# A change to a kernel

A Trainium2 kernel in Tile for eight cores. Each change is traced through the code before it is run; then its result is given, and at the end why.

## The inputs

From the reference program:

~~~python
D_MODEL = 1024
BATCH = 1
SEQ = 512
DEPTH = 2
GRID_W = 64
N_MIXERS = 2
NA_HEADS = 16
NA_HEAD_DIM = D_MODEL // NA_HEADS
NA_ROWS_MAX = 8
NA_KW = 16
NA_QB = 16
NA_KC = NA_QB + NA_KW
NEG_INF = -1e30
RW_HEAD = 64
RW_HEADS = D_MODEL // RW_HEAD
RW_DECAY_LORA = max(32, int(round(1.8 * D_MODEL ** 0.5 / 32)) * 32)
RW_ICLR_LORA = max(32, int(round(1.8 * D_MODEL ** 0.5 / 32)) * 32)
RW_GATE_LORA = max(32, int(round(0.6 * D_MODEL ** 0.8 / 32)) * 32)
RW_GN_EPS = 64e-5
D_FF = 2816
LN_EPS = 1e-5
DN_ALPHA = (2 * DEPTH) ** 0.25
DN_BETA = (8 * DEPTH) ** -0.25
kernel_name = "hybrid_natten_rwkv7_macaron_deepnorm"
_drawn_inputs = setup_float32
def setup_float32(seed: int = 0) -> dict:
    key = jax.random.key(0)
    ks = iter(jax.random.split(key, 32))
    D, F = D_MODEL, D_FF
    n_a = (DEPTH + 1) // 2
    n_b = DEPTH // 2
    nrm = lambda shape, s: jax.random.normal(next(ks), shape, jnp.float32) * s
    return {
        'x': nrm((BATCH, SEQ, D), 1.0),
        'ffn_w_in': nrm((DEPTH, 2, D, 2 * F), D ** -0.5),
        'ffn_w_out': nrm((DEPTH, 2, F, D), F ** -0.5 * DN_BETA),
        'ln_g': 1.0 + nrm((DEPTH, 3, D), 0.02),
        'ln_b': nrm((DEPTH, 3, D), 0.02),
        'na_w_qkv': nrm((n_a, D, 3 * D), D ** -0.5),
        'na_b_qkv': nrm((n_a, 3 * D), 0.02),
        'na_rpb': nrm((n_a, NA_HEADS, 2 * NA_ROWS_MAX - 1, 2 * NA_KW - 1), 0.02),
        'na_w_o': nrm((n_a, D, D), D ** -0.5 * DN_BETA),
        'na_b_o': nrm((n_a, D), 0.02),
        'rw_mix': jax.random.uniform(next(ks), (n_b, 6, D), jnp.float32),
        'rw_w_rkv': nrm((n_b, 3, D, D), D ** -0.5),
        'rw_w0': jax.random.uniform(next(ks), (n_b, 2, D), jnp.float32, -6.0, 0.0),
        'rw_w1': nrm((n_b, 2, D, RW_DECAY_LORA), D ** -0.5),
        'rw_w2': nrm((n_b, 2, RW_DECAY_LORA, D), 0.5 * RW_DECAY_LORA ** -0.5),
        'rw_a0': nrm((n_b, 2, D), 0.1),
        'rw_a1': nrm((n_b, 2, D, RW_ICLR_LORA), D ** -0.5),
        'rw_a2': nrm((n_b, 2, RW_ICLR_LORA, D), 0.5 * RW_ICLR_LORA ** -0.5),
        'rw_g1': nrm((n_b, D, RW_GATE_LORA), D ** -0.5),
        'rw_g2': nrm((n_b, RW_GATE_LORA, D), RW_GATE_LORA ** -0.5),
        'rw_k_k': 0.85 + nrm((n_b, D), 0.02),
        'rw_k_a': 1.0 + nrm((n_b, D), 0.02),
        'rw_r_k': nrm((n_b, RW_HEADS, RW_HEAD), 0.1),
        'rw_lnx_g': 1.0 + nrm((n_b, D), 0.02),
        'rw_lnx_b': nrm((n_b, D), 0.02),
        'rw_w_out': nrm((n_b, D, D), D ** -0.5 * DN_BETA),
    }
def setup_float32(seed=0):
    import zlib
    import numpy as np
    out = dict(_drawn_inputs(seed))
    spreads = {}
    factors = {'na_b_qkv': 6.971,
     'na_rpb': 33.338,
     'na_b_o': 3.519,
     'rw_w1': 8.0,
     'rw_w2': 8.0,
     'rw_a0': 7.185,
     'rw_k_k': 64.0,
     'rw_k_a': 8.0,
     'rw_lnx_g': 28.653,
     'rw_lnx_b': 27.211}
    for name, (base, spread) in spreads.items():
        noise = np.random.default_rng([zlib.crc32(name.encode()), seed]).standard_normal(out[name].shape)
        drawn = base * np.exp(spread * noise) if base else spread * noise
        out[name] = __import__('jax').numpy.asarray(drawn.astype(out[name].dtype))
    for name, factor in factors.items():
        out[name] = (out[name] * factor).astype(out[name].dtype)
    return out
def setup_inputs():
    return {k: jnp.asarray(v).astype(jnp.bfloat16) for k, v in setup_float32(0).items()}
~~~

## The kernel

This version passes the check below. Parts that the changes do not touch are left out, as marked.

~~~python
import math
from concourse import mybir
import concourse.bass as bass
BF = mybir.dt.bfloat16
F32 = mybir.dt.float32
ACT = mybir.ActivationFunctionType
ALU = mybir.AluOpType
AX = mybir.AxisListType
C8 = ("core_a", "core_b", "hbm")
G8 = [list(range(8))]
ALPHA = 4 ** 0.25
LN_EPS = 1e-5
GN_EPS = 64e-5
DECAY_C = math.exp(-0.5)
# ... lines 15 to 32 left out
def kernel(tc, ins, outs):
    nc = tc.nc
    out = outs[0]
    pid = nc.partition_id()
# ... lines 37 to 42 left out
    ):
        def bank(dt=F32, n=512):
            return pp.tile([128, n], dt, tag="ps", name="ps")
        flip = [0]
        def evac(o, i, eng=None):
            if eng is None:
                eng = "av"[flip[0] % 2]
                flip[0] += 1
            if eng == "v":
                nc.vector.tensor_copy(o, i)
            else:
                nc.scalar.copy(o, i)
        def open_pool(name, bufs):
            g = tc.sbuf_pool(name=name, bufs=bufs, reuse_waits="tile")
# ... lines 57 to 60 left out
        def after_(i, after, why="order"):
            if after is not None:
                tc.add_manual_dep(i.ins, after.ins.name, SYNC, reason=why)
            return i
        def dma(o, i, after=None):
            return after_(nc.sync.dma_start(out=o, in_=i), after, "load order")
        wz = cp.tile([128, 512], BF, name="wz")
        nc.vector.memset(wz[:], 0.0)
        def warm(n, src=None):
            ps = bank()
            src = wz[:] if src is None else src
            for _ in range(n):
                nc.tensor.matmul(ps[:, 0:src.shape[-1]], wz[:, 0:128], src, start=True, stop=True)
# ... lines 74 to 78 left out
        ident = cp.tile([128, 128], BF, name="ident")
        nc.gpsimd.tensor_copy(ident[:], ident_f[:])
        w_in, w_out = {}, {}
        def load_win(l, s, after=None):
# ... lines 83 to 89 left out
        def load_wout(l, s, after=None):
# ... lines 91 to 95 left out
        xin_pool = tc.sbuf_pool(name="xinp", bufs=1, reuse_waits="tile")
# ... lines 97 to 118 left out
        rpb_d = nc.dram_tensor("rpb_pad", [1008], BF)
# ... lines 120 to 130 left out
        xg = [new_xg(0), new_xg(1)]
# ... lines 132 to 149 left out
        vf = cp.tile([128, 9], F32, name="vf")
# ... lines 151 to 160 left out
        def rsqrt(v, shape, pool, nm):
            I32 = mybir.dt.int32
            y = pool.tile(shape, F32, name=nm + "y", tag=nm + "y")
            t = pool.tile(shape, F32, name=nm + "t", tag=nm + "t")
            nc.vector.tensor_scalar(y[:].bitcast(I32), v[:].bitcast(I32), -0.5, float(0x5F3759DF), op0=ALU.mult, op1=ALU.add)
            for _ in range(2):
                nc.vector.tensor_tensor(t[:], y[:], y[:], ALU.mult)
                nc.vector.scalar_tensor_tensor(t[:], t[:], -0.5, v[:], op0=ALU.mult, op1=ALU.mult)
                nc.vector.scalar_tensor_tensor(y[:], t[:], 1.5, y[:], op0=ALU.add, op1=ALU.mult)
            return y
# ... lines 171 to 180 left out
        def ln_b_(l, s, state, h, xbf):
            T = 32
# ... lines 183 to 206 left out
        def all_gather(dst, src):
            with tc.collective(replica_groups=G8, shared_outs=[dst], sems=1) as cc:
                inc = cc.remote_dma_broadcast_einops(dst, src, remote_sem=cc.sems[0], repeat="R p f -> S p R f")
                cc.wait_inc(cc.sems[0], inc, acquire=[dst])
        def all_to_all(dst, src):
            with tc.collective(replica_groups=G8, shared_outs=[dst], sems=1) as cc:
                inc = cc.remote_dma_broadcast_einops(dst, src, remote_sem=cc.sems[0], rearrange="R p S f -> S p R f")
                cc.wait_inc(cc.sems[0], inc, acquire=[dst])
# ... lines 215 to 222 left out
        marks = {}
        class Ffn:
# ... lines 225 to 259 left out
            def s2(self, h):
                wo, hT = w_out[self.l, self.s], self.hT[h]
                part = fp.tile([128, 8, 8, 32], BF, name="part", tag="part")
                for jp in range(4):
# ... lines 264 to 269 left out
                    evac(part[:, :, jp * 2:jp * 2 + 2, :].rearrange("p s j t -> p j s t"),
                         ps[:].rearrange("p (j s t) -> p j s t", j=2, s=8))
                self.recv[h] = fp.tile([128, 8, 256], BF, name="recv", tag="recv")
                all_to_all(self.recv[h][:], part[:].rearrange("p s j t -> p s (j t)"))
            def s3a(self, h):
                zp = bank()
                for r in range(8):
                    i = nc.tensor.matmul(zp[:, 0:256], i025[:], self.recv[h][:, r, :], start=(r == 0), stop=(r == 7))
                    marks.setdefault(("sum", self.l, self.s, h), i)
                self.st[h] = ln_a(zp[:, 0:256].rearrange("p (j t) -> p j t", j=8), h)
            def s3b(self, h):
                l, s = self.l, self.s
                xbf = fp.tile([128, 8, 32], BF, name="xbf", tag="xbf") if (l, s) != (1, 0) else own[:, h]
                upd = ln_b(l, 0 if s == 0 else 2, self.st[h], h, xbf[:])
                if self.final is None:
# ... lines 285 to 299 stand in the diff
                for r in range(8):
                    i = nc.tensor.matmul(zp[:, j * 32:(j + 1) * 32], wmat[:, r, j * 128:(j + 1) * 128], orv[:, r, :],
                                         start=(r == 0), stop=(r == 7))
                    marks.setdefault(mark, i)
            return ln_a(zp[:, 0:256].rearrange("p (j t) -> p j t", j=8), h)
        def own_b(l, st, h):
            xbf = fp.tile([128, 8, 32], BF, name="xbf", tag="xbf")
            upd = ln_b(l, 1, st, h, xbf[:])
            x = gather_x(h, xbf[:].rearrange("p j t -> p (j t)"))
            upd()
            return x
# ... lines 311 to 319 left out
        def att_loads():
            dma(rpb_row[:, 32:32 + 930], ins["na_rpb"].rearrange("a h r c -> a (h r c)"))
            dma(rpb_d[:].rearrange("(o n) -> o n", o=1), rpb_row[:])
            for hf in range(2):
                t = at1.tile([128, 296], BF, name=f"rpbx{hf}")
                for h in range(2):
                    base = 32 + h * 465 + (4 - hf * 4) * 31 - 16
                    src = bass.AP(tensor=rpb_d, offset=base, ap=[[31, 4], [1, 16], [1, 272]])
                    dma(t[h * 64:h * 64 + 64, 0:272], src)
                rpb_x.append(t)
        def att_masks():
# ... lines 331 to 347 left out
            for n in range(4):
                qs = at1.tile([128, 1], F32, name=f"qs{n}")
# ... lines 350 to 357 left out
        def att_bias():
            for n in range(4):
                off = KC0[n] - 16 * n + 16
                for hf in range(2):
                    src = bass.AP(tensor=rpb_x[hf][:].tensor, offset=rpb_x[hf][:, off:off + 1].offset, ap=[list(rpb_x[hf][:].ap[0]), [31, 8], [1, 32]])
                    after_(nc.vector.tensor_tensor(bt[:, hf, n], src, msk[:, n:n + 1, :].to_broadcast([128, 8, 32]), ALU.add), marks["sum", 0, 0, 1])
# ... lines 364 to 389 left out
        def att_core(op1, ap):
# ... lines 391 to 418 left out
            orv = op1.tile([128, 2, 8, 32], BF, name="orv")
            opss = []
            for t in range(4):
# ... lines 422 to 440 left out
                if np_ == 1:
                    ob = ap.tile([128, 256], BF, name="ob", tag="ob")
# ... lines 443 to 446 left out
        def to_channels(tok, pool, nm, n):
            w = pool.tile([128, n, 2, 64], BF, name=nm + "w", tag=nm + "w")
            nc.vector.tensor_copy(w[:], tok.rearrange("p (i h o) -> p i h o", h=2, o=1).to_broadcast([128, n, 2, 64]))
            ps = bank()
            for i in range(n):
                nc.tensor.matmul(ps[:, i * 128:(i + 1) * 128], w[:, i].rearrange("p h c -> p (h c)"), ident[:], start=True, stop=True)
            return ps
        def mm_heads(o, lhsT, rhs, first=True):
            for e in HS:
                nc.tensor.matmul(o(e), lhsT(e), rhs(e), start=first, stop=True, skip_group_check=not first)
        def zero_bank():
            ps = bank()
            nc.tensor.matmul(ps[:], ident[:], zeros[:], start=True, stop=True, skip_group_check=True)
            return ps
        def c8(t):
            return t[:].rearrange("p (c t) -> p c t", t=64)
        def rwkv(f10, xbf_own, op1):
            pg1, pre = open_pool("rwpre", 1)
# ... lines 465 to 486 stand in the diff
                    nc.tensor.matmul(acc[u][:, h * 256:(h + 1) * 256].rearrange("p (r t) -> p r t", r=8), w[:, u, j, :], src[h][:, :, j, :],
                                     start=False, stop=True, skip_group_check=True)
            for u in (1, 0, 2):
                acc[u] = zero_bank()
            for u in (1, 0, 2):
                x_part(u, xg, w_rkv, 0)
                if u == 1:
# ... lines 494 to 530 stand in the diff
                nc.tensor.matmul(nps[:, i * 2:i * 2 + 2], ksq[:, i * 128:(i + 1) * 128], hsel[:], start=True, stop=True)
# ... lines 532 to 562 stand in the diff
            Lx = [[op1.tile([128, 8, 64], BF, name=f"L{z}{q}") for q in range(2)] for z in range(2)]
            Ltx = [[op1.tile([128, 8, 64], BF, name=f"Lt{z}{q}") for q in range(2)] for z in range(2)]
            Xx = [[op1.tile([128, 8, 64], BF, name=f"X{z}{q}") for q in range(2)] for z in range(2)]
            Dt = op1.tile([128, 2, 8], F32, name="Dt")
            kz = [pre.tile([128, 512], BF, name=f"kz{z}") for z in range(2)]
            Ep = [pre.tile([128, 8, 66], BF, name=f"Ep{z}") for z in range(2)]
            En = [pre.tile([128, 8, 66], BF, name=f"En{z}") for z in range(2)]
# ... lines 570 to 663 stand in the diff
            ig1, inv = open_pool("rwinv", 1)
            ig2, ap = open_pool("rwinv2", 2)
            gh = [inv.tile([128, 8, 2, 64], BF, name=f"gh{z}") for z in range(2)]
            qT = [inv.tile([128, 512], BF, name=f"qT{z}") for z in range(2)]
# ... lines 668 to 700 stand in the diff
                    c = k if z == 0 else 7 - k
                    cs = slice(c * 64, (c + 1) * 64)
                    if k < 7:
# ... lines 704 to 745 stand in the diff
        for u in range(3):
            dma(w_qkv[:, :, u, :], ins["na_w_qkv"][0, :, bass.ds(pid * 128 + u * 1024, 128)].rearrange("(j p) n -> p j n", p=128))
        nc.gpsimd.memset(qbd[:], 0.0)
        x_half(0)
        att_masks()
        rwp = wp
        w_rkv = rwp.tile([128, 3, 8, 128], BF, name="wrkv")
        lw = rwp.tile([128, 8, 416], BF, name="lw")
        rkv2 = rwp.tile([128, 3, 8, 128], BF, name="wrkv2")
        lw2 = rwp.tile([128, 8, 416], BF, name="lw2")
        w2z = rwp.tile([128, 2, 128], BF, name="w2z")
        a2z = rwp.tile([128, 2, 128], BF, name="a2z")
        g2 = rwp.tile([128, 2, 128], BF, name="g2")
        mixh = rwp.tile([128, 6, 8], BF, name="mixh")
        def load_rkv(after):
# ... lines 761 to 783 left out
        for u, mi in ((1, 2), (0, 0), (2, 3)):
            fills += mix_w(w_rkv[:, u], rkv2[:, u], mi, 128)
        for c0, cn, mi in ((0, 128, 1), (128, 128, 4), (256, 160, 5)):
            fills += mix_w(lw[:, :, c0:c0 + cn], lw2[:, :, c0:c0 + cn], mi, cn)
        hself = rwp.tile([128, 2], F32, name="hself")
        hsel = rwp.tile([128, 2], BF, name="hsel")
        hsel64 = rwp.tile([128, 2], BF, name="hsel64")
        vh = rwp.tile([128, 4], F32, name="vh")
        ka = rwp.tile([128, 2], F32, name="ka")
        bdf = rwp.tile([128, 128], F32, name="bdf")
        bd1 = rwp.tile([128, 128], BF, name="bd1")
        bd64 = rwp.tile([128, 128], BF, name="bd64")
        bdrk = rwp.tile([128, 128], BF, name="bdrk")
        mk = rwp.tile([128, 2, 2, 64], BF, name="mk")
        mkl = rwp.tile([128, 2, 64], BF, name="mkl")
# ... lines 799 to 804 stand in the diff
            nc.gpsimd.memset(w2z[:], 0.0)
            nc.gpsimd.memset(a2z[:], 0.0)
            nc.gpsimd.tensor_scalar(mixh[:].rearrange('p m j -> p (m j)'), mxf[:, 0:48], 1.0, None, op0=ALU.mult)
            nc.gpsimd.memset(hself[:], 0.0)
# ... lines 809 to 811 left out
            nc.gpsimd.tensor_scalar(hsel64[:], hself[:], 1.0 / 64, None, op0=ALU.mult)
            nc.gpsimd.tensor_scalar(vh[:], vf[:, 0:4], 0.5, None, op0=ALU.mult)
            nc.gpsimd.tensor_scalar(ka[:, 0:1], vf[:, 5:6], 0.5, None, op0=ALU.mult)
            nc.gpsimd.tensor_scalar(ka[:, 1:2], vf[:, 5:6], -0.5, 1.0, op0=ALU.mult, op1=ALU.add)
# ... lines 816 to 819 left out
            nc.gpsimd.tensor_scalar(bd64[:], bdf[:], 1.0 / 64, None, op0=ALU.mult)
            nc.gpsimd.tensor_scalar(bdrk[:], bdf[:], vf[:, 6:7], None, op0=ALU.mult)
            mf = rwp.tile([128, 128], BF, name="mf")
            for z in range(2):
                sg = 1 if z == 0 else -1
                for q in range(3):
# ... lines 826 to 829 left out
                        nc.gpsimd.affine_select(mf[:], bd1[:], pattern=[[-sg, 128]], compare_op=ALU.is_ge, fill=0.0,
                                                base=-1, channel_multiplier=sg)
                    for e in HS:
                        nc.gpsimd.tensor_copy(mk[e, z, q, :] if q < 2 else mkl[e, z, :], mf[e, e])
# ... lines 834 to 839 stand in the diff
            nc.gpsimd.memset(zeros[:], 0.0)
        def setup_b():
            nc.gpsimd.tensor_copy(bqf[:], mxf[:, 56:59])
            nc.gpsimd.tensor_scalar(bqf[:, 0:1], bqf[:, 0:1], 0.125, None, op0=ALU.mult)
            nc.gpsimd.tensor_scalar(lnb2[:], mxf[:, 48:56], 1.0 / ALPHA, None, op0=ALU.mult)
            nc.gpsimd.tensor_tensor(lnb2[:], lnb2[:], lnf[:, 1, 0, 0, :], ALU.add)
        f = Ffn(0, 0)
        f.s1_first(xg[0])
        x_half(1)
        f.s2(0)
        f.s1(1, xg[1], (0, 1))
# ... lines 851 to 853 left out
        f.s1(1, xg[1], (2,))
# ... lines 855 to 871 left out
        orv = att_core(at1, at2)
        sts = [own_a(w_o, orv[:, h], h, ("own0", h)) for h in range(2)]
        load_win(1, 0, marks["own0", 0])
        xs = [own_b(0, sts[h], h) for h in range(2)]
# ... lines 876 to 892 left out
        rw_wo = wp.tile([128, 8, 1024], BF, name="rw_wo", tag="wo", bufs=1)
# ... lines 894 to 905 left out
        g.s1(1, f.xs[1], (2,))
        rwo(1, marks["sum", 1, 0, 0])
# ... lines 908 to 910 left out
        xs = rwkv(g, own, q1)
# ... lines 912 to 914 left out
        f.s1(0, xs[0])
        f.s2(0)
        f.s1(1, xs[1], (0, 1))
        f.s3a(0)
        f.s1(1, xs[1], (2,))
# ... lines 920 to 925 stand in the diff
~~~

## The check

Each version is built for the chip and then run in the instruction-level simulator with its race detector on. The run must end, and the outputs must be finite and agree with the reference within bounds. A version can fail by a data race, a semaphore race, a deadlock, NaN or inf, wrong values, a read of memory that it has not written, or a refusal by the build. The simulator fills memory that was never written with NaN and refuses most reads of bytes that still belong to an earlier tile. Tile gives a tile its slot at its first write; tiles of one tag take their slots in the order in which the code first writes them, while other ready work may be reordered; a deadlock over slots is found when the kernel is built.

## Change 1, to the kernel above

~~~diff
--- before.py
+++ after.py
@@ -285,15 +285,18 @@
                     self.xs[h] = gather_x(h, xbf[:].rearrange("p j t -> p (j t)"))
                     upd()
                     return
-                ps = bank(BF, 1024)
-                for j in range(8):
-                    nc.tensor.transpose(ps[0:32, j * 128:(j + 1) * 128], xbf[:, j, :], ident[:])
+                self.xs[h] = xbf
+            def s4(self, h, after=None):
+                xbf = self.xs[h]
                 ot = self.final.tile([32, 1024], BF, name="ot", tag="ot", bufs=2)
-                nc.scalar.copy(ot[:, 0:512], ps[0:32, 0:512])
-                nc.vector.tensor_copy(ot[:, 512:1024], ps[0:32, 512:1024])
+                for q in range(2):
+                    ps = bank(BF, 1024)
+                    for j in range(4):
+                        nc.tensor.transpose(ps[0:32, j * 128:(j + 1) * 128], xbf[:, q * 4 + j, :], ident[:])
+                    evac(ot[:, q * 512:(q + 1) * 512], ps[0:32, 0:512], "va"[q])
                 og = self.final.tile([32, 8, 1024], BF, name="og", tag="og", bufs=2)
                 all_gather(og[:], ot[:])
-                nc.sync.dma_start(out=out[0, h * 256:(h + 1) * 256, :].rearrange("(r t) d -> t r d", r=8), in_=og[:])
+                dma(out[0, h * 256:(h + 1) * 256, :].rearrange("(r t) d -> t r d", r=8), og[:], after)
         def own_a(wmat, orv, h, mark=None):
             zp = bank()
             for j in range(8):
@@ -465,22 +468,33 @@
             xg = f10.xs
             xx = [fp.tile([128, 8, 8, 32], BF, name=f"xx{h}", tag="recv") for h in range(2)]
             ss = [fp.tile([128, 8, 8, 32], BF, name=f"ss{h}", tag="part") for h in range(2)]
-            def shift(h):
+            e31 = pre.tile([128, 17, 8], BF, name="e31")
+            e0 = pre.tile([128, 17, 8], BF, name="e0")
+            nc.gpsimd.memset(e31[:, 0, :], 0.0)
+            nc.gpsimd.memset(e0[:, 16, :], 0.0)
+            xxo = pre.tile([128, 2, 8, 32], BF, name="xxo")
+            def edges(h):
+                nc.vector.tensor_copy(e31[:, h * 8 + 1:h * 8 + 9, :], xg[h][:, :, :, 31])
+                nc.vector.tensor_copy(e0[:, h * 8:h * 8 + 8, :], xg[h][:, :, :, 0])
+            def own_shift():
+                nc.vector.tensor_tensor(xxo[:, :, :, 1:31], xbf_own[:, :, :, 0:30], xbf_own[:, :, :, 2:32], ALU.add)
+                return
+            def own_edges():
+                for h in range(2):
+                    nc.vector.tensor_tensor(xxo[:, h, :, 0], xbf_own[:, h, :, 1], e31[:, bass.ds(pid + 8 * h, 1), :].rearrange("p o j -> p (o j)"), ALU.add)
+                    nc.vector.tensor_tensor(xxo[:, h, :, 31], xbf_own[:, h, :, 30], e0[:, bass.ds(pid + 8 * h + 1, 1), :].rearrange("p o j -> p (o j)"), ALU.add)
+                nc.vector.scalar_tensor_tensor(xxo[:], xxo[:], 0.5, xbf_own[:], op0=ALU.mult, op1=ALU.subtract)
+            def shift_in(h):
                 x, s = xg[h], ss[h]
                 nc.vector.tensor_tensor(s[:, 0:6, :, 1:31], x[:, 0:6, :, 0:30], x[:, 0:6, :, 2:32], ALU.add)
                 nc.gpsimd.tensor_tensor(s[:, 6:8, :, 1:31], x[:, 6:8, :, 0:30], x[:, 6:8, :, 2:32], ALU.add)
-                nc.vector.tensor_tensor(s[:, 1:8, :, 0], x[:, 0:7, :, 31], x[:, 1:8, :, 1], ALU.add)
-                nc.vector.tensor_tensor(s[:, 0:7, :, 31], x[:, 0:7, :, 30], x[:, 1:8, :, 0], ALU.add)
-                if h == 0:
-                    nc.vector.tensor_copy(s[:, 0, :, 0], x[:, 0, :, 1])
-                    nc.vector.scalar_tensor_tensor(xx[0][:, 0:7], s[:, 0:7], 0.5, x[:, 0:7], op0=ALU.mult, op1=ALU.subtract)
-                else:
-                    nc.vector.tensor_tensor(ss[0][:, 7, :, 31], xg[0][:, 7, :, 30], x[:, 0, :, 0], ALU.add)
-                    nc.vector.tensor_tensor(s[:, 0, :, 0], xg[0][:, 7, :, 31], x[:, 0, :, 1], ALU.add)
-                    nc.vector.tensor_copy(s[:, 7, :, 31], x[:, 7, :, 30])
-                    nc.vector.scalar_tensor_tensor(xx[0][:, 7], ss[0][:, 7], 0.5, xg[0][:, 7], op0=ALU.mult, op1=ALU.subtract)
-                    nc.vector.scalar_tensor_tensor(xx[1][:], s[:], 0.5, x[:], op0=ALU.mult, op1=ALU.subtract)
-            shift(0)
+                nc.vector.tensor_tensor(s[:, :, :, 0], e31[:, h * 8:h * 8 + 8, :], x[:, :, :, 1], ALU.add)
+            def shift_out(h):
+                x, s = xg[h], ss[h]
+                nc.vector.tensor_tensor(s[:, :, :, 31], x[:, :, :, 30], e0[:, h * 8 + 1:h * 8 + 9, :], ALU.add)
+                for q in range(2):
+                    qs = slice(q * 4, q * 4 + 4)
+                    nc.vector.scalar_tensor_tensor(xx[h][:, :, qs], s[:, :, qs], 0.5, x[:, :, qs], op0=ALU.mult, op1=ALU.subtract)
             acc = {}
             def x_part(u, src, w, h):
                 for j in range(8):
@@ -494,37 +508,46 @@
                     f10.s3a(1)
                 elif u == 0:
                     f10.s3b(1)
-            shift(1)
-            xxo = pre.tile([128, 2, 8, 32], BF, name="xxo")
-            for h in range(2):
-                nc.gpsimd.tensor_copy(xxo[:, h], xx[h][:, bass.ds(pid, 1)].rearrange("p o j t -> p (o j) t"))
-            for u in (1, 0, 2):
-                x_part(u, xg, w_rkv, 1)
             hp = bank()
-            for m in range(4):
-                mn = 128 if m < 3 else 32
-                o = hp[0:mn, m * 64:(m + 1) * 64].rearrange("p (h t) -> p h t", h=2)
-                for j in range(8):
-                    nc.tensor.matmul(o, lw[:, j, m * 128:m * 128 + mn], xbf_own[:, :, j, :], start=(j == 0), stop=False)
-                for j in range(8):
-                    nc.tensor.matmul(o, lw2[:, j, m * 128:m * 128 + mn], xxo[:, :, j, :], start=False, stop=(j == 7))
+            def lora1(w, src, first):
+                for m in range(4):
+                    mn = 128 if m < 3 else 32
+                    o = hp[0:mn, m * 64:(m + 1) * 64].rearrange("p (h t) -> p h t", h=2)
+                    for j in range(8):
+                        nc.tensor.matmul(o, w[:, j, m * 128:m * 128 + mn], src[:, :, j, :], start=False, stop=True, skip_group_check=True)
+            nc.tensor.matmul(hp[:], ident[:], zeros[:], start=True, stop=True, skip_group_check=True)
+            lora1(lw, xbf_own, True)
+            own_shift()
+            edges(0)
+            shift_in(0)
+            warm(12, xxo[:].rearrange("p h j t -> p (h j t)"))
+            edges(1)
+            own_edges()
+            lora1(lw2, xxo, False)
             hid = pre.tile([128, 4, 64], BF, name="hid")
             nc.gpsimd.memset(hid[:, 3, :], 0.0)
+            sgt = pre.tile([128, 2, 64], F32, name="sgt")
             nc.scalar.activation(hid[:, 0, :], hp[:, 0:64], ACT.Tanh)
-            nc.vector.tensor_copy(hid[:, 1, :], hp[:, 64:128])
-            sgt = pre.tile([128, 2, 64], F32, name="sgt")
             nc.scalar.activation(sgt[:, 0, :], hp[:, 128:192], ACT.Tanh, scale=0.5)
             nc.scalar.activation(sgt[0:32, 1, :], hp[0:32, 192:256], ACT.Tanh, scale=0.5)
+            nc.scalar.copy(hid[:, 1, :], hp[:, 64:128])
             nc.vector.tensor_scalar(hid[:, 2, :], sgt[:, 0, :], 0.5, 0.5, op0=ALU.mult, op1=ALU.add)
             nc.vector.tensor_scalar(hid[0:32, 3, :], sgt[0:32, 1, :], 0.5, 0.5, op0=ALU.mult, op1=ALU.add)
             ha = pre.tile([128, 8, 4, 2, 32], BF, name="ha")
             all_gather(ha[:].rearrange("p r m h t -> p r (m h t)"), hid[:].rearrange("p m t -> p (m t)"))
             hv = ha[:].rearrange("p r m h t -> p m h r t")
+            shift_out(0)
+            shift_in(1)
+            shift_out(1)
+            x_part(1, xg, w_rkv, 1)
+            for h in range(2):
+                x_part(1, xx, rkv2, h)
+            x_part(0, xg, w_rkv, 1)
             kb = pre.tile([128, 512], BF, name="kb")
             ksq = pre.tile([128, 512], BF, name="ksq")
-            for h in range(2):
-                x_part(1, xx, rkv2, h)
             nc.scalar.activation(ksq[:], acc[1][:], ACT.Square, scale=vf[:, 4:5])
+            kks = pre.tile([128, 512], F32, name="kks", tag="kks")
+            nc.scalar.activation(kks[:], acc[1][:], ACT.Identity, scale=nkk[:, 0:1])
             nc.scalar.copy(kb[:], acc[1][:])
             nps = bank()
             for i in range(4):
@@ -532,31 +555,41 @@
             sn = pre.tile([128, 8], F32, name="sn")
             nc.vector.tensor_scalar(sn[:], nps[:, 0:8], 1e-24, None, op0=ALU.max)
             rn8 = rsqrt(sn, [128, 8], pre, "kkn")
-            for u in (0, 2):
-                for h in range(2):
-                    x_part(u, xx, rkv2, h)
+            lam = [pre.tile([128, 512], F32, name=f"lam{z}", tag=f"lam{z}") for z in range(2)]
+            cum = [pre.tile([128, 512], F32, name=f"cum{z}") for z in range(2)]
+            ta = [pre.tile([128, 512], BF, name=f"ta{z}") for z in range(2)]
+            for z in range(2):
+                ps = bank()
+                nc.tensor.matmul(ps[:].rearrange("p (h r t) -> p h r t", h=2, r=8), w2z[:, z, :], hv[:, 0], start=True, stop=True)
+                nc.scalar.activation(lam[z][:], ps[:], ACT.Tanh, bias=vh[:, z:z + 1], scale=0.5)
+                nc.vector.tensor_scalar(lam[z][:], lam[z][:], 1.0, -0.5 * DECAY_C, op0=ALU.add, op1=ALU.mult)
             rn = to_channels(rn8[:], pre, "rn", 4)
+            for z in range(2):
+                ps = bank()
+                nc.tensor.matmul(ps[:].rearrange("p (h r t) -> p h r t", h=2, r=8), a2z[:, z, :], hv[:, 1], start=True, stop=True)
+                nc.scalar.activation(ta[z][:], ps[:], ACT.Tanh, bias=vh[:, 2 + z:3 + z], scale=0.5)
             kkn = pre.tile([128, 512], BF, name="kkn")
             kkh = pre.tile([128, 512], BF, name="kkh")
-            kks = pre.tile([128, 512], F32, name="kks", tag="kks")
-            nc.scalar.activation(kks[:], acc[1][:], ACT.Identity, scale=nkk[:, 0:1])
-            nc.vector.tensor_tensor(kkn[:], kks[:], rn[:], ALU.mult)
-            nc.vector.tensor_scalar(kkh[:], kkn[:], -0.5, None, op0=ALU.mult)
-            rb = pre.tile([128, 512], BF, name="rb")
-            nc.scalar.copy(rb[:], acc[0][:])
-            vb = pre.tile([128, 512], BF, name="vb")
-            nc.scalar.copy(vb[:], acc[2][:])
-            def tr64(src):
+            for h in range(2):
+                x_part(0, xx, rkv2, h)
+            x_part(2, xg, w_rkv, 1)
+            for h in range(2):
+                x_part(2, xx, rkv2, h)
+            def tr64(src, rhs=None):
+                if rhs is not None:
+                    ps = bank()
+                    for c in range(8):
+                        mm_heads(lambda e: ps[e, c * 64:(c + 1) * 64], lambda e: src[e, c, :], lambda e: rhs[e, e])
+                    return c8(ps)
                 tp = bank(BF, 1024)
                 for c in range(8):
                     for e in HS:
                         nc.tensor.transpose(tp[e, c * 64:(c + 1) * 64], src[e, c, :], ident[e, e])
                 return tp[:, 0:512].rearrange("p (c d) -> p c d", c=8)
-            vt = op1.tile([128, 8, 64], BF, name="vt")
-            evac(vt[:], tr64(c8(vb)), "v")
             ar = [op1.tile([128, 8, 2, 64], BF, name=f"ar{z}") for z in range(2)]
             bk = [op1.tile([128, 2, 8, 64], BF, name=f"bk{z}") for z in range(2)]
-            sc = [op1.tile([128, 2, 8, 2, 64], BF, name=f"sc{z}") for z in range(2)]
+            Rb = [op1.tile([128, 8, 64], BF, name=f"Rb{z}") for z in range(2)]
+            Mk = [op1.tile([128, 8, 2, 64], BF, name=f"Mk{z}") for z in range(2)]
             yx = [op1.tile([128, 8, 2, 64], BF, name=f"yx{z}") for z in range(2)]
             bt_ = [op1.tile([128, 8, 64], BF, name=f"btok{z}") for z in range(2)]
             kt_ = [op1.tile([128, 8, 64], BF, name=f"ktok{z}") for z in range(2)]
@@ -570,94 +603,101 @@
             for z in range(2):
                 nc.gpsimd.memset(Ep[z][:, :, 0:1], 1.0)
                 nc.gpsimd.memset(En[z][:, :, 0:1], 1.0)
-            lam = [pre.tile([128, 512], F32, name=f"lam{z}", tag=f"lam{z}") for z in range(2)]
-            cum = [pre.tile([128, 512], F32, name=f"cum{z}") for z in range(2)]
-            ta = [pre.tile([128, 512], BF, name=f"ta{z}") for z in range(2)]
-            for z in range(2):
+            lo, hi = slice(0, 64), slice(1, 65)
+            a_d = [Ep[0][:, :, lo], En[1][:, :, hi]]
+            r_d = [Ep[0][:, :, hi], En[1][:, :, lo]]
+            b_d = [En[0][:, :, hi], Ep[1][:, :, lo]]
+            nc.vector.tensor_tensor_scan(cum[0][:], cmask[:].rearrange("p c t -> p (c t)"), lam[0][:], 0.0, op0=ALU.mult, op1=ALU.add)
+            nc.vector.tensor_tensor(kkn[:], kks[:], rn[:], ALU.mult)
+            nc.vector.tensor_scalar(kkh[:], kkn[:], -0.5, None, op0=ALU.mult)
+            for z in range(2):
+                if z == 1:
+                    nc.vector.tensor_tensor_scan(cum[1][:], cmask[:].rearrange("p c t -> p (c t)"), lam[1][:], 0.0, op0=ALU.mult, op1=ALU.add)
+                for t, sgn in ((Ep[z], 1.0), (En[z], -1.0)) if z == 0 else ((En[z], -1.0), (Ep[z], 1.0)):
+                    nc.scalar.activation(t[:, :, 1:65], c8(cum[z]), ACT.Exp, scale=sgn)
+                ba = pre.tile([128, 512], BF, name=f"ba{z}")
+                nc.vector.scalar_tensor_tensor(ba[:], ta[z][:], 1.0, kkh[:], op0=ALU.add, op1=ALU.mult)
+                nc.vector.tensor_tensor(ar[z][:, :, 0, :], c8(kkn), a_d[z], ALU.mult)
+                nc.vector.tensor_tensor(bk[z][:, 0], c8(ba), b_d[z], ALU.mult)
                 ps = bank()
-                nc.tensor.matmul(ps[:].rearrange("p (h r t) -> p h r t", h=2, r=8), w2z[:, z, :], hv[:, 0], start=True, stop=True)
-                nc.scalar.activation(lam[z][:], ps[:], ACT.Tanh, bias=vh[:, z:z + 1], scale=0.5)
-                nc.vector.tensor_scalar(lam[z][:], lam[z][:], 1.0, -0.5 * DECAY_C, op0=ALU.add, op1=ALU.mult)
-                nc.vector.tensor_tensor_scan(cum[z][:], cmask[:].rearrange("p c t -> p (c t)"), lam[z][:], 0.0, op0=ALU.mult, op1=ALU.add)
+                for c in range(8):
+                    mm_heads(lambda e: ps[e, c * 64:(c + 1) * 64], lambda e: ar[z][e, c, 0, :], lambda e: bk[z][e, 0, c, :])
+                nc.vector.tensor_tensor(Lx[z][0][:], c8(ps), mkl[:, z:z + 1, :].to_broadcast([128, 8, 64]), ALU.mult)
                 ps = bank()
-                nc.tensor.matmul(ps[:].rearrange("p (h r t) -> p h r t", h=2, r=8), a2z[:, z, :], hv[:, 1], start=True, stop=True)
-                nc.scalar.activation(ta[z][:], ps[:], ACT.Tanh, bias=vh[:, 2 + z:3 + z], scale=0.5)
+                for c in range(8):
+                    mm_heads(lambda e: ps[e, c * 64:(c + 1) * 64], lambda e: bk[z][e, 0, c, :], lambda e: ar[z][e, c, 0, :])
+                nc.vector.tensor_tensor(Ltx[z][0][:], c8(ps), mk[:, z, 0:1, :].to_broadcast([128, 8, 64]), ALU.mult)
+                nc.gpsimd.tensor_tensor(Xx[z][0][:], Ltx[z][0][:], idc[:].rearrange("p (o t) -> p o t", o=1).to_broadcast([128, 8, 64]), ALU.add)
+            for lev in range(5):
+                a, b = lev % 2, (lev + 1) % 2
+                for z in range(2):
+                    Lc, Lt = Lx[z][a], Ltx[z][a]
+                    p1 = bank()
+                    for c in range(8):
+                        mm_heads(lambda e: p1[e, c * 64:(c + 1) * 64], lambda e: Lt[e, c, :], lambda e: Lc[e, c, :])
+                    evac(Lx[z][b][:], c8(p1), "a")
+                    if lev < 4:
+                        p2 = bank()
+                        for c in range(8):
+                            mm_heads(lambda e: p2[e, c * 64:(c + 1) * 64], lambda e: Lc[e, c, :], lambda e: Lt[e, c, :])
+                        evac(Ltx[z][b][:], c8(p2), "av"[z])
+                for z in range(2):
+                    p3 = bank()
+                    for c in range(8):
+                        mm_heads(lambda e: p3[e, c * 64:(c + 1) * 64], lambda e: Lx[z][b][e, c, :], lambda e: Xx[z][a][e, c, :])
+                    nc.vector.tensor_tensor(Xx[z][b][:], c8(p3), Xx[z][a][:], ALU.add)
+            rb = pre.tile([128, 512], BF, name="rb")
+            nc.scalar.copy(rb[:], acc[0][:])
+            vb = pre.tile([128, 512], BF, name="vb")
+            nc.scalar.copy(vb[:], acc[2][:])
+            vt = op1.tile([128, 8, 64], BF, name="vt")
+            evac(vt[:], tr64(c8(vb), cen), "a")
+            for z in range(2):
+                nc.scalar.activation(Dt[:, z, :].rearrange("p (c o) -> p c o", o=1), c8(cum[z])[:, :, 63:64], ACT.Exp)
+                fz = pre.tile([128, 512], BF, name=f"fz{z}")
+                nc.vector.tensor_scalar(fz[:], ta[z][:], ka[:, 0:1], ka[:, 1:2], op0=ALU.mult, op1=ALU.add)
+                nc.vector.tensor_tensor(kz[z][:], fz[:], kb[:], ALU.mult)
+                nc.vector.tensor_tensor(bk[z][:, 1], c8(kz[z]), b_d[z], ALU.mult)
+                nc.vector.tensor_tensor(ar[z][:, :, 1, :], c8(rb), r_d[z], ALU.mult)
+                for cc in range(2):
+                    ps = bank()
+                    for c in range(4):
+                        mm_heads(lambda e: ps[e, c * 128:(c + 1) * 128], lambda e: bk[z][e, 1, cc * 4 + c, :],
+                                 lambda e: ar[z][e, cc * 4 + c].rearrange("p a t -> p (a t)"))
+                    nc.vector.tensor_tensor(Mk[z][:, cc * 4:cc * 4 + 4].rearrange("p c a t -> p c (a t)"),
+                                            ps[:].rearrange("p (c t) -> p c t", c=4),
+                                            mk[:, z:z + 1].rearrange("p o a t -> p o (a t)").to_broadcast([128, 4, 128]), ALU.mult)
+                evac(yx[z][:, :, 1, :], tr64(ar[z][:, :, 0, :]), "a")
+                ps = bank()
+                for c in range(8):
+                    mm_heads(lambda e: ps[e, c * 64:(c + 1) * 64], lambda e: Mk[z][e, c, 0, :], lambda e: vt[e, c, :])
+                evac(yx[z][:, :, 0, :], c8(ps), "a")
+                ps = bank()
+                for c in range(8):
+                    mm_heads(lambda e: ps[e, c * 64:(c + 1) * 64], lambda e: bk[z][e, 0, c, :], lambda e: ar[z][e, c, 1, :])
+                nc.vector.tensor_tensor(Rb[z][:], c8(ps), mk[:, z, 1:2, :].to_broadcast([128, 8, 64]), ALU.mult)
+                evac(bt_[z][:], tr64(bk[z][:, 0]), "v")
+                evac(kt_[z][:], tr64(bk[z][:, 1]), "a")
+            rks = pre.tile([128, 512], BF, name="rks")
+            nc.gpsimd.tensor_tensor(rks[:], kz[0][:], kz[1][:], ALU.add)
+            nc.gpsimd.tensor_tensor(rks[:], rks[:], rb[:], ALU.mult)
             gps = bank()
             gv = gps[:].rearrange("p (h r t) -> p h r t", h=2, r=8)
             nc.tensor.matmul(gv, g2[:, 0, :], hv[:, 2], start=True, stop=False)
             nc.tensor.matmul(gv, g2[0:32, 1, :], hv[0:32, 3], start=False, stop=True)
             gb = pre.tile([128, 512], BF, name="gb")
             ga = op1.tile([128, 512], BF, name="ga")
-            for z in range(2):
-                nc.scalar.activation(Ep[z][:, :, 1:65], c8(cum[z]), ACT.Exp)
-                nc.scalar.activation(En[z][:, :, 1:65], c8(cum[z]), ACT.Exp, scale=-1.0)
-                nc.scalar.activation(Dt[:, z, :].rearrange("p (c o) -> p c o", o=1), c8(cum[z])[:, :, 63:64], ACT.Exp)
-                fz = pre.tile([128, 512], BF, name=f"fz{z}")
-                nc.vector.tensor_scalar(fz[:], ta[z][:], ka[:, 0:1], ka[:, 1:2], op0=ALU.mult, op1=ALU.add)
-                nc.vector.tensor_tensor(kz[z][:], fz[:], kb[:], ALU.mult)
-                ba = pre.tile([128, 512], BF, name=f"ba{z}")
-                nc.vector.scalar_tensor_tensor(ba[:], ta[z][:], 1.0, kkh[:], op0=ALU.add, op1=ALU.mult)
-                lo, hi = slice(0, 64), slice(1, 65)
-                a_d, r_d, b_d = (Ep[0][:, :, lo], Ep[0][:, :, hi], En[0][:, :, hi]) if z == 0 else (En[1][:, :, hi], En[1][:, :, lo], Ep[1][:, :, lo])
-                nc.vector.tensor_tensor(ar[z][:, :, 0, :], c8(kkn), a_d, ALU.mult)
-                nc.vector.tensor_tensor(bk[z][:, 0], c8(ba), b_d, ALU.mult)
-                nc.vector.tensor_tensor(ar[z][:, :, 1, :], c8(rb), r_d, ALU.mult)
-                nc.vector.tensor_tensor(bk[z][:, 1], c8(kz[z]), b_d, ALU.mult)
-                ps = bank()
-                for c in range(8):
-                    mm_heads(lambda e: ps[e, c * 64:(c + 1) * 64], lambda e: ar[z][e, c, 0, :], lambda e: bk[z][e, 0, c, :])
-                nc.vector.tensor_tensor(Lx[z][0][:], c8(ps), mkl[:, z:z + 1, :].to_broadcast([128, 8, 64]), ALU.mult)
-                for kind in range(2):
-                    for cc in range(2):
-                        ps = bank()
-                        for c in range(4):
-                            mm_heads(lambda e: ps[e, c * 128:(c + 1) * 128], lambda e: bk[z][e, kind, cc * 4 + c, :],
-                                     lambda e: ar[z][e, cc * 4 + c].rearrange("p a t -> p (a t)"))
-                        nc.vector.tensor_tensor(sc[z][:, kind, cc * 4:cc * 4 + 4].rearrange("p c a t -> p c (a t)"),
-                                                ps[:].rearrange("p (c t) -> p c t", c=4),
-                                                mk[:, z:z + 1].rearrange("p o a t -> p o (a t)").to_broadcast([128, 4, 128]), ALU.mult)
-                nc.gpsimd.tensor_tensor(Xx[z][0][:], sc[z][:, 0, :, 0, :], idc[:].rearrange("p (o t) -> p o t", o=1).to_broadcast([128, 8, 64]), ALU.add)
-                evac(yx[z][:, :, 1, :], tr64(ar[z][:, :, 0, :]), "a")
-                evac(bt_[z][:], tr64(bk[z][:, 0]), "a")
-                evac(kt_[z][:], tr64(bk[z][:, 1]), "a")
-                ps = bank()
-                for c in range(8):
-                    mm_heads(lambda e: ps[e, c * 64:(c + 1) * 64], lambda e: sc[z][e, 1, c, 0, :], lambda e: vt[e, c, :])
-                evac(yx[z][:, :, 0, :], c8(ps), "a")
-            rks = pre.tile([128, 512], BF, name="rks")
-            nc.gpsimd.tensor_tensor(rks[:], kz[0][:], kz[1][:], ALU.add)
-            nc.gpsimd.tensor_tensor(rks[:], rks[:], rb[:], ALU.mult)
-            for lev in range(5):
-                a, b = lev % 2, (lev + 1) % 2
-                for z in range(2):
-                    Lc = Lx[z][a]
-                    Lt = (lambda e, c: sc[z][e, 0, c, 0, :]) if lev == 0 else (lambda e, c: Ltx[z][a][e, c, :])
-                    p1 = bank()
-                    for c in range(8):
-                        mm_heads(lambda e: p1[e, c * 64:(c + 1) * 64], lambda e: Lt(e, c), lambda e: Lc[e, c, :])
-                    evac(Lx[z][b][:], c8(p1), "a")
-                    if lev < 4:
-                        p2 = bank()
-                        for c in range(8):
-                            mm_heads(lambda e: p2[e, c * 64:(c + 1) * 64], lambda e: Lc[e, c, :], lambda e: Lt(e, c))
-                        evac(Ltx[z][b][:], c8(p2), "av"[z])
-                for z in range(2):
-                    p3 = bank()
-                    for c in range(8):
-                        mm_heads(lambda e: p3[e, c * 64:(c + 1) * 64], lambda e: Lx[z][b][e, c, :], lambda e: Xx[z][a][e, c, :])
-                    nc.vector.tensor_tensor(Xx[z][b][:], c8(p3), Xx[z][a][:], ALU.add)
-                if lev == 0:
-                    bps = bank()
-                    marks["inv"] = nc.tensor.matmul(bps[:], bdrk[:], rks[:], start=True, stop=True)
-                    bon = pre.tile([128, 512], F32, name="bon", tag="lam0")
-                    gbb = op1.tile([128, 512], F32, name="gbb")
-                    nc.scalar.copy(gb[:], gps[:])
-                    nc.gpsimd.tensor_scalar(ga[:], gb[:], vf[:, 7:8], None, op0=ALU.mult)
-                    bsb = pre.tile([128, 512], F32, name="bsb", tag="kks")
-                    nc.scalar.copy(bsb[:], bps[:])
-                    nc.gpsimd.tensor_tensor(bon[:], bsb[:], vb[:], ALU.mult)
-                    nc.gpsimd.tensor_scalar(bon[:], bon[:], vf[:, 8:9], None, op0=ALU.add)
-                    nc.gpsimd.tensor_tensor(gbb[:], bon[:], gb[:], ALU.mult)
+            nc.scalar.copy(gb[:], gps[:])
+            nc.gpsimd.tensor_scalar(ga[:], gb[:], vf[:, 7:8], None, op0=ALU.mult)
+            bps = bank()
+            marks["inv"] = nc.tensor.matmul(bps[:], bdrk[:], rks[:], start=True, stop=True)
+            bon = pre.tile([128, 512], F32, name="bon", tag="lam0")
+            gbb = op1.tile([128, 512], F32, name="gbb")
+            bsb = pre.tile([128, 512], F32, name="bsb", tag="kks")
+            nc.scalar.copy(bsb[:], bps[:])
+            nc.gpsimd.tensor_tensor(bon[:], bsb[:], vb[:], ALU.mult)
+            nc.gpsimd.tensor_scalar(bon[:], bon[:], vf[:, 8:9], None, op0=ALU.add)
+            nc.gpsimd.tensor_tensor(gbb[:], bon[:], gb[:], ALU.mult)
             load_win(1, 1, marks["inv"])
             load_wout(1, 1, marks["inv"])
             close_pool(pg1)
@@ -668,33 +708,34 @@
             ph = [inv.tile([128, 8, 64], BF, name=f"phi{z}") for z in range(2)]
             zb = {}
             for z in range(2):
+                zb[z] = zero_bank()
+                for c in range(8):
+                    mm_heads(lambda e: zb[z][e, c * 64:(c + 1) * 64], lambda e: kt_[z][e, c, :], lambda e: vt[e, c, :], first=False)
+            yp = zero_bank()
+            for z in range(2):
+                for c in range(8):
+                    mm_heads(lambda e: yp[e, c * 64:(c + 1) * 64], lambda e: vt[e, c, :], lambda e: Mk[z][e, c, 1, :], first=False)
+            for z in range(2):
                 for cc in range(2):
                     ps = bank()
                     for c in range(4):
                         mm_heads(lambda e: ps[e, c * 128:(c + 1) * 128], lambda e: Xx[z][1][e, cc * 4 + c, :],
                                  lambda e: yx[z][e, cc * 4 + c].rearrange("p a c -> p (a c)"))
                     evac(gh[z][:, cc * 4:cc * 4 + 4].rearrange("p c a d -> p (c a d)"), ps[:], "av"[cc])
+            for z in range(2):
                 ps = bank()
                 nc.tensor.matmul(ps[:].rearrange("p (c d) -> p c d", d=64), ident[:], idr[:], start=True, stop=True, skip_group_check=True)
                 for c in range(8):
                     mm_heads(lambda e: ps[e, c * 64:(c + 1) * 64], lambda e: gh[z][e, c, 1, :], lambda e: bt_[z][e, c, :], first=False)
                 evac(ph[z][:], c8(ps), "a")
-                zb[z] = zero_bank()
                 for c in range(8):
-                    o = lambda e: zb[z][e, c * 64:(c + 1) * 64]
-                    mm_heads(o, lambda e: bt_[z][e, c, :], lambda e: gh[z][e, c, 0, :], first=False)
-                    mm_heads(o, lambda e: kt_[z][e, c, :], lambda e: vt[e, c, :], first=False)
+                    mm_heads(lambda e: zb[z][e, c * 64:(c + 1) * 64], lambda e: bt_[z][e, c, :], lambda e: gh[z][e, c, 0, :], first=False)
+            for z in range(2):
                 ps = bank()
                 nc.tensor.matmul(ps[:].rearrange("p (c t) -> p c t", c=8), ident[:], ar[z][:, :, 1, :], start=True, stop=True, skip_group_check=True)
                 for c in range(8):
-                    mm_heads(lambda e: ps[e, c * 64:(c + 1) * 64], lambda e: gh[z][e, c, 1, :], lambda e: sc[z][e, 0, c, 1, :], first=False)
-                evac(qT[z][:], ps[:], "v")
-            yp = zero_bank()
-            for c in range(8):
-                for z in range(2):
-                    o = lambda e: yp[e, c * 64:(c + 1) * 64]
-                    mm_heads(o, lambda e: gh[z][e, c, 0, :], lambda e: sc[z][e, 0, c, 1, :], first=False)
-                    mm_heads(o, lambda e: vt[e, c, :], lambda e: sc[z][e, 1, c, 1, :], first=False)
+                    mm_heads(lambda e: ps[e, c * 64:(c + 1) * 64], lambda e: gh[z][e, c, 1, :], lambda e: Rb[z][e, c, :], first=False)
+                evac(qT[z][:], ps[:], "a")
             Z = {}
             for k in range(8):
                 for z in range(2):
@@ -704,42 +745,42 @@
                         o = zb[z][:, cs]
                         if k > 0:
                             mm_heads(lambda e: zb[z][e, cs], lambda e: ph[z][e, c, :], lambda e: Z[z][e, :], first=False)
-                        zn = ap.tile([128, 64], BF, name=f"Z{z}", tag=f"Z{z}")
+                        zn = ap.tile([128, 64], BF, name=f"Z{z}", tag=f"Z{z}", bufs=8)
                         d = Dt[:, 0, c:c + 1] if z == 0 else Dt[:, 1, c - 1:c]
                         nc.vector.tensor_scalar(zn[:], o, d, None, op0=ALU.mult)
                     if k > 0:
                         mm_heads(lambda e: yp[e, cs], lambda e: Z[z][e, :], lambda e: qT[z][e, cs], first=False)
+                    mm_heads(lambda e: yp[e, cs], lambda e: gh[z][e, c, 0, :], lambda e: Rb[z][e, c, :], first=False)
                     Z[z] = zn
             orv = op1.tile([128, 2, 8, 32], BF, name="orv2")
+            y2 = inv.tile([128, 512], BF, name="y2")
+            st = bank()
+            for h in range(2):
+                nc.scalar.activation(y2[:, h * 256:(h + 1) * 256], yp[:, h * 256:(h + 1) * 256], ACT.Square)
+                for i in (2 * h, 2 * h + 1):
+                    nc.tensor.matmul(st[:, i * 2:i * 2 + 2], y2[:, i * 128:(i + 1) * 128], hsel64[:], start=True, stop=True)
+            warm(12, y2[:])
+            v = inv.tile([128, 8], F32, name="gv")
+            nc.vector.tensor_scalar(v[:], st[:, 0:8], GN_EPS, None, op0=ALU.add)
+            rr = rsqrt(v, [128, 8], inv, "gn")
+            yg = inv.tile([128, 512], F32, name="yg")
+            nc.vector.tensor_tensor(yg[:], yp[:], ga[:], ALU.mult)
+            rs_c = to_channels(rr[:], inv, "grs", 4)
+            ob = inv.tile([128, 2, 8, 32], BF, name="ob2")
             for h in range(2):
                 sl = slice(h * 256, (h + 1) * 256)
-                yb = ap.tile([128, 256], BF, name="yb", tag="yb")
-                nc.scalar.copy(yb[:], yp[:, sl])
-                mp = bank()
-                nc.tensor.matmul(mp[:, 0:256], bd64[:], yb[:], start=True, stop=True)
-                mus = ap.tile([128, 256], F32, name="mus", tag="mus")
-                nc.scalar.copy(mus[:], mp[:, 0:256])
-                yc = ap.tile([128, 256], F32, name="yc", tag="yc")
-                nc.vector.tensor_tensor(yc[:], yp[:, sl], mus[:], ALU.subtract)
-                y2 = ap.tile([128, 256], BF, name="y2", tag="y2")
-                nc.scalar.activation(y2[:], yc[:], ACT.Square)
-                st = bank()
-                for i in range(2):
-                    nc.tensor.matmul(st[:, i * 2:i * 2 + 2], y2[:, i * 128:(i + 1) * 128], hsel64[:], start=True, stop=True)
-                nc.gpsimd.tensor_tensor(yc[:], yc[:], ga[:, sl], ALU.mult)
-                v = ap.tile([128, 4], F32, name="gv", tag="gv")
-                nc.vector.tensor_scalar(v[:], st[:, 0:4], GN_EPS, None, op0=ALU.add)
-                rr = rsqrt(v, [128, 4], ap, "gn")
-                rs_c = to_channels(rr[:], ap, "grs", 2)
-                nc.vector.tensor_tensor(yc[:], yc[:], rs_c[:, 0:256], ALU.mult)
-                ob = ap.tile([128, 256], BF, name="ob2", tag="ob")
-                nc.vector.tensor_tensor(ob[:], yc[:], gbb[:, sl], ALU.add)
-                all_to_all(orv[:, h], ob[:].rearrange("p (s t) -> p s t", s=8))
+                nc.vector.tensor_tensor(yg[:, sl], yg[:, sl], rs_c[:, sl], ALU.mult)
+                nc.vector.tensor_tensor(ob[:, h].rearrange("p s t -> p (s t)"), yg[:, sl], gbb[:, sl], ALU.add)
+                all_to_all(orv[:, h], ob[:, h])
             close_pool(ig2)
             close_pool(ig1)
-            sts = [own_a(rw_wo, orv[:, h], h) for h in range(2)]
-            xs = [own_b(1, sts[h], h) for h in range(2)]
-            warm(14, sts[1][1][:].rearrange("p j a t -> p (j a t)"))
+            xs = []
+            sts = []
+            for h in range(2):
+                sts.append(own_a(rw_wo, orv[:, h], h))
+            for h in range(2):
+                xs.append(own_b(1, sts[h], h))
+            warm(10, sts[1][1][:].rearrange("p j a t -> p (j a t)"))
             return xs
         att_loads()
         w_qkv = at1.tile([128, 8, 3, 128], BF, name="wqkv")
@@ -799,6 +840,7 @@
         idc = rwp.tile([128, 64], BF, name="idc")
         idr = rwp.tile([128, 8, 64], BF, name="idr")
         nkk = rwp.tile([128, 1], F32, name="nkk")
+        cen = rwp.tile([128, 128], BF, name="cen")
         cmask = rwp.tile([128, 8, 64], BF, name="cmask")
         zeros = rwp.tile([128, 512], BF, name="zeros")
         def rwkv_consts():
@@ -834,6 +876,7 @@
             for e in HS:
                 nc.gpsimd.tensor_copy(idc[e, :], ident[e, e])
             nc.gpsimd.tensor_copy(idr[:], idc[:].rearrange("p (o t) -> p o t", o=1).to_broadcast([128, 8, 64]))
+            nc.gpsimd.tensor_tensor(cen[:], ident[:], bd64[:], ALU.subtract)
             nc.gpsimd.tensor_scalar(nkk[:], vf[:, 4:5], -1.0, None, op0=ALU.mult)
             nc.gpsimd.memset(cmask[:], 1.0)
             nc.gpsimd.memset(cmask[:, :, 0:1], 0.0)
@@ -920,6 +963,8 @@
         f.s3b(0)
         f.s2(1)
         f.s3a(1)
+        f.s4(0, marks["sum", 1, 1, 1])
         f.s3b(1)
+        f.s4(1)
         close_pool(fg)
         close_pool(fpg)
~~~

### Trace

1. Hunks in order.
- Ffn tail: `s3b` stores `self.xs[h] = xbf`. New `s4` does two four-transpose banks, `evac`s to `ot`, the gather, and `dma(..., after)`.
- rwkv head: `shift` becomes `edges`, `own_shift`, `own_edges`, `shift_in`, `shift_out`. New tiles `e31`, `e0` [128,17,8]; `xxo` moves up.
- LoRA: `hp` is zeroed by a matmul and `lora1` runs with `start=False`. A `warm(12, xxo...)` is added. The `x_part` calls are reordered and `kks` moves.
- `lam`, `cum`, `ta` move up; `tr64` gains `rhs`; `sc` is replaced by `Rb` and `Mk`.
- The scan, exponentials and inverse move; `vt` is made with `cen`; `yx`, `bt_`, `kt_` and the bonus follow.
- `zb`, `yp` start early, and `gh`, `ph`, `qT` loops are split.
- Tag `Z{z}` gets `bufs=8`; the group norm runs over both halves without a mean; `warm(12, y2)` and `warm(10, ...)`.
- `cen` is declared and filled; the tail calls `s4`.

2. `s4`. Does `xbf` survive until read? The tail is `f.s3a(1)`, `f.s4(0, marks["sum", 1, 1, 1])`, `f.s3b(1)`, `f.s4(1)`. `s4(0)` traces its transposes before `s3b(1)` allocates the next `xbf`, so even a single slot works. The mark is set in `s3a(1)` by `marks.setdefault(("sum", self.l, self.s, h), i)`, before its use. For q=1 the transposes read `xbf[:, 4..7, :]`, and `ot` columns 512:1024 are written; q=0 writes 0:512. All 1024 are written before the gather.

3. Edge tables. `e31` row 0 is memset; `edges(0)` writes rows 1..8, `edges(1)` rows 9..16: 17 rows. `e0` gets rows 0..7, 8..15, and memset row 16: 17 rows. Are the indices right? For core pid and half h, the previous block's token 31 is row 8h+pid, since block r sits at row 8h+1+r; `bass.ds(pid + 8 * h, 1)` matches. The next block's token 0 is row 8h+pid+1, which also matches. Core 0, h=0 takes the zero row; core 7, h=1 takes row 16, zero. Core 0, h=1 takes row 8, block 7 of half 0. Values agree with the removed `shift`.

4. `shift_in`/`shift_out`. Columns 1:31, 0 and 31 of `ss[h]` are each written before `scalar_tensor_tensor(xx[h]...)`. `shift_in(0)` needs only `e31[:, 0:8]`, from the memset and `edges(0)`. `shift_out(0)` needs `e0[:, 1:9]`, whose row 8 comes from `edges(1)`, which stands earlier in the code. Those closures hold.

5. `xxo`. Who writes which of its 32 columns, and when? It is `pre.tile([128, 2, 8, 32], BF)`, newly allocated, with no memset.
- `own_shift()` runs `tensor_tensor(xxo[:, :, :, 1:31], ...)` and then `return`. Columns 0 and 31 remain untouched.
- `edges(0)` and `shift_in(0)` write `e31`, `e0` and `ss[0]` only.
- `warm(12, xxo[:].rearrange("p h j t -> p (h j t)"))` follows.
- `edges(1)`, then `own_edges()`, which is where `xxo[:, h, :, 0]` and `xxo[:, h, :, 31]` are first written.

6. What does that `warm` read? With `src` given, `src.shape[-1]` is 2*8*32 = 512, so each of 12 matmuls is `matmul(ps[:, 0:512], wz[:, 0:128], src, ...)`. The moving operand covers all 512 elements in a partition. Of these, 2*8*2 = 32 elements (t=0 and t=31 for each h, j) have no writer yet: element 0, element 31, 32, 63, up to 480 and 511.

7. Could the scheduler put `own_edges` in front of the warm matmuls and so rescue the read? The dependency tracker works from the traced order: the matmuls come first and read the bytes, `own_edges` writes them later, so the edge is write-after-read and makes `own_edges` wait for the matmuls. The read-after-write edge leads only to `own_shift`. So on every schedule the edge columns are read before a first write. It also does not depend on pid.

8. Does it matter that the weights `wz` are zero and the bank is discarded? The result is never evacuated, so the output values would not change by it. But the read itself is of unwritten bytes: either the NaN fill, or bytes last owned by a tile of an earlier pool. Both kinds are failures under the check as unwritten reads. A zero weight times NaN would also give NaN in PSUM.

9. Remaining places: `hp`. The zero matmul clears the bank and writes 512 columns over 128 partitions; later matmuls accumulate with `start=False`. The Trainium skill's PSUM page states that a matmul without the first flag adds where the bit is set, which the zeroing matmul has done. The m=3 rows above 32 stay zero, and `hid[:, 3]` is memset.

10. Centring. `cen = ident - bd64`, entries 63/64 and -1/64, exact in bf16. `tr64(c8(vb), cen)` gives lhsT [64 channels, 64 tokens] against [64,64], a centred token-major `vt`. The recurrence is linear in the value channel, so `yp` has zero head mean and dropping the mean is sound; the bonus still uses uncentred `vb`. `bd64` is filled earlier on the same engine.

11. `Mk`, `Rb`, `Ltx`. `Mk[..., 0/1]` replaces `sc[:, 1]`, `Rb` replaces `sc[:, 0, :, 1]`, and `Ltx[z][0]` replaces `sc[:, 0, :, 0]`; masks `mk[:, z, 0]`, `mk[:, z, 1]` agree. Five levels end in `Xx[z][1]`, as read afterwards. Per partition `sc` was 8192 bytes in total; `Rb` and `Mk` take 2048 + 4096, so no growth there.

12. Chain and norm. At k=0 only the `gh`·`Rb` term is added; at k=7 both terms run and no `Z` is made. `d` for z=1 uses c-1 with c = 7-k, at k=6 index 0: legal. `y2` is fully written before its `warm`; `st` columns 0:8 come from i=0..3 before `tensor_scalar(v...)`.

13. Weighing. One fault is certain: the `warm` over `xxo` reads the t=0 and t=31 columns ahead of `own_edges`. It comes early in `rwkv`. NaN in the discarded bank is the secondary form of the same fault. The forecast is a failure as a read of never-written (or previously owned) memory.

Verdict before the run: it reads memory that it has not written, or goes out of bounds (chance of passing: 4 in 100).

### Result

The version read memory that it had not written, or went out of bounds.

~~~text
concourse.bass_interp.WorkerFailure: Worker process crashed during simulation: 1 (exit code 1), 2 (exit code 1), 3 (exit code 1), 4 (exit code 1), 5 (exit code 1), 6 (exit code 1), 7 (exit code 1), 8 (exit code 1)
Worker 1 raised RuntimeError: Attempt to read data for sbuf tensor xxo_1851 (id: 229) accessed memory that's potentially conflicting with
- ob_914 (line 445, id: 141)
(The other workers' errors are in this exception's `raised`, and on stderr.)
~~~

## Trying a fix

Steps 5 and 6 found it: the 32 edge elements of `xxo` that `warm(12, xxo...)` reads ahead of `own_edges()` are what the message refuses, some of them as bytes still `ob_914`'s. Zeroing `xxo` where it is made gives them a writer and keeps the filler matmuls in place.

~~~diff
--- before.py
+++ after.py
@@ -474,4 +474,5 @@
             nc.gpsimd.memset(e0[:, 16, :], 0.0)
             xxo = pre.tile([128, 2, 8, 32], BF, name="xxo")
+            nc.gpsimd.memset(xxo[:], 0.0)
             def edges(h):
                 nc.vector.tensor_copy(e31[:, h * 8 + 1:h * 8 + 9, :], xg[h][:, :, :, 31])
~~~

The memset writes all 512 elements per partition before `own_shift`, so the twelve matmuls read zeros at the edges and sums elsewhere. `own_edges` waits for those reads and then writes the real edge values before `lora1(lw2, xxo, False)`. No tile or bank is added, so space and slots stay as they were. The remaining risk is a later fault that this early stop hid, in the reordered banks, the group norm or the collectives. Chance of passing: 84 in 100.

The patched version passed the check.

The run confirms that with `xxo` zeroed whole, the early `warm` and the rest of change 1 pass the check; the patched version was not run on a chip. The patch cures the fault: every element read now has a writer. `own_shift()` now also waits for the Pool memset. Moving the `warm` behind `own_edges()` is another place to mend, at the cost of its place ahead of the edge work; no run tested that.

## Why change 1 failed

The deciding rule is the check's own: it refuses most reads of bytes that still belong to an earlier tile, this matmul's among them, whatever becomes of the result. Before the change no `warm` read `xxo`, and a `tensor_copy` into `xxo[:, h]` for each half filled the whole tile ahead of its readers.

By the code, only the checker objects: the weights are `wz` zeros and `warm` never hands its bank on, so stale bytes reach no result. The memset therefore changes no output; it gives defined bytes to a read whose result is thrown away. A chip was not run.

The trace in hindsight. The forecast was right. Step 5 decided it by listing the writers of `xxo` in order, and step 7 closed the escape through reordering, since the later write waits for the earlier read. Recounted: 32 unwritten elements of 512, `e31` and `e0` rows 0 to 16, and 8192 bytes of `sc` against 2048 + 4096 all agree. Step 8 left open NaN fill or an earlier tile's bytes; for worker 1 the message shows the latter for at least some of the bytes. Step 2 rests on left-out lines for which `Ffn` the final `f` is. The patched version leaves the places of steps 9 to 12 as they were, and it passed with them.

To carry over. When a warm-up or other dummy matmul is given a live tile as its operand, check that every element it covers has been written by an instruction traced before it, even if the result is discarded.
